# A change to a kernel

A Trainium2 kernel in raw Bass. Each change is traced through the code before it is run; then its result is given, and at the end why.

## The inputs

From the reference program:

~~~python
D_MODEL = 1024
BATCH = 1
SEQ = 512
DEPTH = 2
GRID_W = 64
CTX_LEN = 256
N_MIXERS = 2
D_FF = 4 * D_MODEL
N_MOD = 6
NORM_EPS = 1e-6
MLA_HEADS = 8
MLA_NOPE = 128
MLA_ROPE = 64
MLA_V = 128
MLA_Q_RANK = 384
MLA_KV_RANK = 256
ROPE_BASE = 10000.0
Q_BLOCK = 128
GLA_HEADS = 4
GLA_DK = D_MODEL // 2 // GLA_HEADS
GLA_DV = D_MODEL // GLA_HEADS
GLA_GATE_RANK = 16
GLA_TAU = 16.0
GLA_CHUNK = 64
N_MIXERS_2 = 4
DN_ALPHA = (2.0 * DEPTH) ** 0.25
DN_BETA = (8.0 * DEPTH) ** -0.25
LN_EPS = 1e-5
GDN_HEADS = 8
GDN_DK = D_MODEL // GDN_HEADS
GDN_DV = D_MODEL // GDN_HEADS
GDN_CONV = 4
GDN_CHUNK = 64
RET_HEADS = 4
RET_DK = D_MODEL // RET_HEADS
RET_DV = 2 * D_MODEL // RET_HEADS
RET_CHUNK = 128
RET_ROPE_BASE = 10000.0
GMLP_CHUNK = 128
GMLP_WIDTH = 2 * D_MODEL
GMLP_GROUPS = 8
SB_HEADS = 16
SB_DH = D_MODEL // SB_HEADS
SB_BLOCK = 128
FFN_HIDDEN = ((8 * D_MODEL // 3 + 255) // 256) * 256
FFN_CONV = 3
F32 = jnp.float32
_drawn_inputs = setup_inputs
def setup_inputs(seed=0):
    out = dict(first_inputs(seed))
    for name, value in second_inputs(seed + 1).items():
        if name != "x":
            out[name + "_2"] = value
    return out
def setup_inputs(seed=0):
    import zlib
    import numpy as np
    out = dict(_drawn_inputs(seed))
    spreads = {}
    factors = {'mla_g_q': 8.0,
     'mla_g_kv': 5.35,
     'gla_b_gate': 3.069,
     'gla_g_o': 51.139,
     'cond_b_2': 34.928,
     'ada_b_2': 4.539,
     'ffn_conv_b_2': 8.0,
     'gdn_norm_w_2': 21.352}
    for name, (base, spread) in spreads.items():
        noise = np.random.default_rng([zlib.crc32(name.encode()), seed]).standard_normal(out[name].shape)
        drawn = base * np.exp(spread * noise) if base else spread * noise
        out[name] = jnp.asarray(drawn.astype(out[name].dtype))
    for name, factor in factors.items():
        out[name] = (out[name] * factor).astype(out[name].dtype)
    return out
~~~

## The kernel

This version passes the check below. Parts that the changes do not touch are left out, as marked.

~~~python
import numpy as np
import concourse.bass as bass
from concourse import mybir
from contextlib import ExitStack
ACT = mybir.ActivationFunctionType
ALU = mybir.AluOpType
F32 = mybir.dt.float32
U32 = mybir.dt.uint32
XY = mybir.AxisListType.XY
P = 128
D = 1024
DB = D // P
CTX, SEQ = 256, 512
T = CTX + SEQ
HALF = T // 2
FF = 4096
FFB = FF // P
HID = 2816
HIDB = HID // P
MLA_H, NOPE, ROPE, Q_RANK, KV_RANK = 8, 128, 64, 384, 256
GLA_H, GLA_DV, GATE_RANK = 4, 256, 16
GDN_H = 8
RET_H, RET_DV = 4, 512
ALPHA = (2.0 * 2) ** 0.25
QT, KT = T // P, T // P
# ... lines 26 to 37 left out
]:
    VEC[_name] = (_rows // P, _rows % P, _n)
# ... lines 40 to 47 stand in the diff
    ("gdn_gate", 1, 0, 2), ("gdn_pair", 4, 4, 50), ("gdn_out", 1, 2, 8),
    ("ffn0_up", 11, 2, 2), ("ffn0_down", 4, 2, 2),
# ... lines 50 to 53 left out
_g = _u = 0
for _s, _n, _gi, _ui in STAGES:
# ... lines 56 to 61 stand in the diff
    ("h0", 8), ("cq", 3), ("ckv", 2), ("y0", 8), ("h0m", 8), ("y0m", 8),
    ("h1", 8), ("y1", 8), ("h1m", 8), ("y1m", 8),
# ... lines 64 to 67 left out
class Steps:
    def __init__(self, eng, sem):
        self.eng, self.sem, self.n, self.it, self.per, self.local = eng, sem, 0, None, 0, 0
    def did(self, ins):
        ins.then_inc(self.sem, 1)
        if self.it is None:
            self.n += 1
        else:
            self.local += 1
    def settle(self):
        v = self.n if self.it is None else self.it * self.per + (self.n + self.local)
        self.eng.wait_ge(self.sem, v)
    def enter(self, it, per):
        self.it, self.per, self.local = it, per, 0
    def leave(self, iterations):
        assert self.local == self.per, (self.local, self.per)
        self.n, self.it = self.n + iterations * self.per, None
def first_and_second_block(nc, A, out):
    ctx = ExitStack()
    with ctx:
        def sb(name, shape, dt=F32):
            return ctx.enter_context(nc.sbuf_tensor(name, shape, dt))
        def sem(name):
            return ctx.enter_context(nc.semaphore(name))
        xT = sb("xT", [P, DB, T])
        hT = sb("hT", [P, DB, T])
        arena = sb("arena", [P, FFB * T])
# ... lines 95 to 103 stand in the diff
        sq = sb("sq", [P, 2, T])
        rstd = sb("rstd", [P, T])
# ... lines 106 to 112 left out
        sc = ctx.enter_context(nc.psum_tensor("sc", [P, 2, 2, 512], F32))
# ... lines 114 to 131 left out
        hid2 = carve(HIDB, SEQ)
# ... lines 133 to 138 left out
        krope = carve(2, T)
# ... lines 140 to 202 left out
        r_v = carve(LT, RET_DV)
        r_gate = carve(4, SEQ)
# ... lines 205 to 210 stand in the diff
        lvl_mask = [tab[:, l * P:(l + 1) * P] for l in range(7)]
        causal, last_row, keep128 = tab[:, 896:1024], tab[:, 1024:1152], tab[:, 1152:1664]
        const_in = sem("const_in")
        x_in = sem("x_in")
        gate1_in, ab_in = sem("gate1_in"), sem("ab_in")
        tab_in, rtab_in = sem("tab_in"), sem("rtab_in")
        gate2_in = sem("gate2_in")
        out_done = sem("out_done")
        w_loaded = [sem(f"w_loaded{s}") for s in range(2)]
        w_used = sem("w_used")
        acc_ready = sem("acc_ready")
        acc_free = [sem(f"acc_free{s}") for s in range(2)]
# ... lines 223 to 230 stand in the diff
        n_mul, h_ready = sem("n_mul"), sem("h_ready")
        n_mean, n_cent = sem("n_mean"), sem("n_cent")
        lat_ready, krope_ready = sem("lat_ready"), sem("krope_ready")
        qrope_ready, s_ready = sem("qrope_ready"), sem("s_ready")
        p_max, p_exp, p_ready = sem("p_max"), sem("p_exp"), sem("p_ready")
        relu_free = sem("relu_free")
        gl_ready, gG_ready, gE_ready = sem("gl_ready"), sem("gG_ready"), sem("gE_ready")
        gk_ready, gsq_ready = sem("gk_ready"), sem("gsq_ready")
        g_done = sem("g_done")
        d_rows, d_cols, d_ga, d_gc = sem("d_rows"), sem("d_cols"), sem("d_ga"), sem("d_gc")
        d_masked, d_conv, d_silu = sem("d_masked"), sem("d_conv"), sem("d_silu")
        d_sq, d_std, d_norm, d_diff = sem("d_sq"), sem("d_std"), sem("d_norm"), sem("d_diff")
        d_exp, d_lt, d_lm, d_qe = sem("d_exp"), sem("d_lt"), sem("d_lm"), sem("d_qe")
        d_init, d_rr, d_done, d_glr = sem("d_init"), sem("d_rr"), sem("d_done"), sem("d_glr")
# ... lines 245 to 247 left out
        def unit(stage, j):
            return acc[:, (UNIT0[stage] + j) % 2]
# ... lines 250 to 261 left out
        def emptied(eng, stage, it, j):
            u = UNIT0[stage] + j
            eng.wait_ge(acc_free[u % 2], u // 2 + 1 + it * (UNITS[stage] // 2))
        def claim(eng, stage, it, j):
            u = UNIT0[stage] + j
            if u >= 2:
                eng.wait_ge(acc_free[u % 2], u // 2 + it * (UNITS[stage] // 2))
        def free(ins, stage, j):
            ins.then_inc(acc_free[(UNIT0[stage] + j) % 2], 1)
        def col(name, i):
            t, r, _ = VEC[name]
            return cols[:, t, r + i:r + i + 1]
        def vec(name, i, n):
            t, r, _ = VEC[name]
            return cols[:, t, r + i:r + i + n]
# ... lines 277 to 282 stand in the diff
        vec_sources = [
            ("ada_b", rows2(A["ada_b"])), ("c", rows2(A["c"])), ("c_ctx", rows(A["c_ctx"])), ("c_2", rows2(A["c_2"])),
# ... lines 285 to 295 left out
        def _(sp):
            def slot_free(stage, it, j):
                g = GROUP0[stage] + j
                if g >= 2:
                    sp.wait_ge(w_used, g + it * GROUPS[stage])
                return g % 2
            def load(stage, it, j, src, k, n):
                s = slot_free(stage, it, j)
                dst = wring[s][:, 0:k * n].rearrange("p (k n) -> p k n", k=k)
# ... lines 305 to 318 stand in the diff
                    for j in range(2 * its):
                        load(stage, 0, j, wv[:, :, j * n:(j + 1) * n], k, n)
                    return
# ... lines 322 to 336 stand in the diff
                sp.wait_ge(acc_ready, UNIT0["gla_head"] - UNITS["gla_head"] + 8 + it * UNITS["gla_head"])
                sp.dma_start(gate2[:, :, :], w2[:, :, bass.ds(it * P, P)]).then_inc(gate2_in, 16)
                load("gla_head", it, 0, gq[:, :, bass.ds(it * P, P)], DB, P)
                load("gla_head", it, 1, gk[:, :, bass.ds(it * P, P)], DB, P)
                load("gla_head", it, 2, gv[:, :, bass.ds(it * GLA_DV, GLA_DV)], DB, GLA_DV)
# ... lines 342 to 348 stand in the diff
                    load("gdn_pair", it, j, gi[:, :, bass.ds(it * 256 + j * D, 256)], DB, 256)
            in_columns("gdn_out", A["gdn_w_out_2"], 512, DB)
            def ffn(i):
                up = blocks(A["ffn_up_2"][i])
# ... lines 353 to 359 stand in the diff
                load("ret_head", it, 0, ri[:, :, bass.ds(it * 256, 256)], DB, 256)
                load("ret_head", it, 1, ri[:, :, bass.ds(it * 256 + D, 256)], DB, 256)
# ... lines 362 to 367 left out
            for t in range(LT):
                sp.wait_ge(o_moved, t + 1)
                sp.dma_start(out[0, t * P:(t + 1) * P, :], o_tok[:, t, :]).then_inc(out_done, 16)
            sp.wait_ge(out_done, 16 * LT)
        @block.tensor
        def _(pe):
            def group(stage, it, j, k, n):
                s = loaded(pe, stage, it, j)
                begun[0] = True
                return wring[s][:, 0:k * n].rearrange("p (k n) -> p k n", k=k)
            begun = [False]
            def mm(o, lhsT, rhs, start, stop):
                ins = pe.matmul(o, lhsT, rhs, start=start, stop=stop)
                if begun[0]:
                    ins.then_inc(w_used, 1)
                    begun[0] = False
                return ins
            def linear(u, w, m, x, n, nk, rows=P, at=0):
                for k in range(nk):
                    if n == T:
                        for h in range(2):
                            last = mm(u[at:at + rows, h, 0:HALF], w[:, k, m:m + rows],
                                      x(k)[:, h * HALF:(h + 1) * HALF], k == 0, k == nk - 1)
                    else:
                        last = mm(u[at:at + rows, 0, 0:n], w[:, k, m:m + rows], x(k), k == 0, k == nk - 1)
                return last
            def square_sum(name, n):
                _, b0, nb = NORMS[name]
                for b in range(nb):
                    pe.wait_ge(n_sq, b0 + b + 1)
                    s = sq[:, (b0 + b) % 2]
                    if n == T:
                        for h in range(2):
                            last = pe.matmul(sc[:, 0, h, 0:HALF], ones, s[:, h * HALF:(h + 1) * HALF],
                                             start=b == 0, stop=b == nb - 1)
                    else:
                        last = pe.matmul(sc[:, 0, 0, 0:n], ones, s[:, 0:n], start=b == 0, stop=b == nb - 1)
                    last.then_inc(n_used, 1)
# ... lines 406 to 418 left out
            for b in range(DB):
                if b >= 2:
                    pe.wait_ge(x_moved, b - 1)
                for t in range(QT):
# ... lines 423 to 451 stand in the diff
                if j == 3:
                    w = group("mla_in", 0, 1, DB, KV_RANK + ROPE)
# ... lines 454 to 457 left out
            pe.wait_ge(tab_in, 16)
# ... lines 459 to 465 left out
                      stop=True).then_inc(acc_ready, 1)
# ... lines 467 to 474 stand in the diff
                    claim(pe, S, it, j)
                    linear(unit(S, j), wq, m, lambda k: cq[:, k, :], T, 3).then_inc(acc_ready, 1)
                claim(pe, S, it, 2)
                linear(unit(S, 2), wq, 128, lambda k: cq[:, k, :], T, 3, rows=64)
                linear(unit(S, 2), wq, 320, lambda k: cq[:, k, :], T, 3, rows=64, at=64).then_inc(acc_ready, 1)
                wkv = group(S, it, 1, 2, 512)
                for j, m in ((3, 0), (4, 256)):
                    claim(pe, S, it, j)
                    linear(unit(S, j), wkv, m, lambda k: ckv[:, k, :], T, 2).then_inc(acc_ready, 1)
                wv = wkv.rearrange("p k (h s n) -> p k h s n", h=2, s=2)
# ... lines 485 to 507 left out
                def weigh(n):
                    e, t = n // QT, n % QT
                    nk = 2 if t < 2 else KT
                    pe.wait_ge(p_ready, it * 12 + n + 1)
                    claim(pe, S, it, 10 + 2 * n)
                    for k in range(nk):
# ... lines 514 to 521 stand in the diff
                    last.then_inc(acc_ready, 1)
                scores(0)
                for n in range(2 * QT):
                    if n + 1 < 2 * QT:
                        scores(n + 1)
                    weigh(n)
            def out_proj(stage, x, n, nk, per):
                for j in range(8):
                    if j % per == 0:
                        w = group(stage, 0, j // per, nk, per * P)
                    claim(pe, stage, 0, j)
                    linear(unit(stage, j), w, (j % per) * P, x, n, nk).then_inc(acc_ready, 1)
# ... lines 534 to 540 stand in the diff
                            w = group(up, it, j // 4, DB, 512)
# ... lines 542 to 552 stand in the diff
            mlp(0, T, all_h, lambda k: hid[:, k, :])
# ... lines 554 to 563 left out
            with pe.Fori(0, GLA_H) as it:
# ... lines 565 to 611 left out
                for d in range(2):
                    u = unit(S, 14)[:, d, :]
                    for t in range(LT):
                        a, b = t * P, t * P + 64
                        pe.matmul(u[:, a:a + P], g_kt[:, d, a:a + P], g_qt[:, d, a:a + P], start=True, stop=True)
                        src, dst = (a, b) if d == 0 else (b, a)
# ... lines 618 to 746 left out
                last.then_inc(acc_ready, 1)
# ... lines 748 to 754 stand in the diff
                        claim(pe, up, it, j)
                        for b in range(2):
                            for k in range(DB):
# ... lines 758 to 768 stand in the diff
            ffn(0)
# ... lines 770 to 844 left out
        def _(act):
# ... lines 846 to 860 left out
            def affine(l, q, n, mul0):
                for b in range(DB):
                    act.wait_ge(n_mul, mul0 + b + 1)
                    if n == T:
                        f(hT[:, b, 0:CTX], hT[:, b, 0:CTX], ACT.Identity, scale=dcol[:, l, q, b, 1:2],
                          bias=mod[:, l, 24 * (q // 2) + b, 1:2])
                    f(hT[:, b, CTX:T], hT[:, b, CTX:T], ACT.Identity, scale=dcol[:, l, q, b, 0:1],
                      bias=mod[:, l, 24 * (q // 2) + b, 0:1]).then_inc(h_ready, 1)
            def modulate(l, q, x0):
                for b in range(DB):
                    act.wait_ge(x_ready, x0 + b + 1)
                    f(hT[:, b, CTX:T], xT[:, b, CTX:T], ACT.Identity, scale=dcol[:, l, q, b, 0:1],
                      bias=mod[:, l, 24 * (q // 2) + b, 0:1]).then_inc(h_ready, 1)
            def layer_norm_out(l, i, mul0):
                for b in range(DB):
                    act.wait_ge(n_mul, mul0 + b + 1)
                    f(xT[:, b, CTX:T], xT[:, b, CTX:T], ACT.Identity, scale=col("ln_g_2", (2 * l + i) * DB + b),
                      bias=col("ln_b_2", (2 * l + i) * DB + b)).then_inc(x_ready, 1)
# ... lines 879 to 882 left out
            def const(dst, src, s):
                act.dma_start(dst, src).then_inc(s, 16)
# ... lines 885 to 898 left out
            f(cs[:, :, 1], vec("c_ctx", 0, DB), ACT.Silu).then_inc(c_ready, 1)
# ... lines 900 to 910 stand in the diff
            deviation("h0", T, D)
            act.wait_ge(mod_ready, 1)
# ... lines 913 to 928 left out
            def mlp(i, n):
                up = f"mlp{i}_up"
                with act.Fori(0, 4) as it:
                    for j in range(8):
# ... lines 933 to 935 left out
                        if n == T:
                            ins = f(halves(relu[:, j % 2, :]), u[:, :, 0:HALF], ACT.Relu)
# ... lines 938 to 958 stand in the diff
                st.enter(it, 4)
# ... lines 960 to 963 left out
                act.wait_ge(g_done, it * 1 + 1)
# ... lines 965 to 985 left out
                free(f(rstd[:, 0:SEQ], unit(S, 17)[:, 0, :], ACT.Sqrt, scale=1.0 / GLA_DV, bias=eps[:, 0:1]), S, 17)
# ... lines 987 to 999 stand in the diff
            finished(act, "gdn_gate", 0, 1)
# ... lines 1001 to 1006 left out
            f(sq[0:GDN_H, 0, 0:SEQ], sq[0:GDN_H, 0, 0:SEQ], ACT.Ln, bias=1.0).then_inc(d_ga, 1)
# ... lines 1008 to 1055 left out
            def ffn(i):
                up = f"ffn{i}_up"
                with act.Fori(0, HIDB // 2) as it:
                    finished(act, up, it, 0)
                    act.wait_ge(f_conv, it * 1 + (HIDB // 2 * i + i + 1))
                    free(f(gpad[:, :, 2:SEQ + 2], unit(up, 0), ACT.Copy), up, 0)
                    act.wait_ge(f_conv, it * 1 + (HIDB // 2 * i + i + 2))
                    f(gsilu, gconv, ACT.Silu).then_inc(f_silu, 1)
            layer_norm("gdn_out", "ln0", 0, 0, 32, 32)
            modulate(2, 2, 32)
# ... lines 1066 to 1071 stand in the diff
                finished(act, S, it, 0)
                free(f(r_raw[:, 0], unit(S, 0), ACT.Copy), S, 0)
# ... lines 1074 to 1092 left out
        def _(dve):
            st = Steps(dve, dve_step)
            tt, ts, stt, cp = dve.tensor_tensor, dve.tensor_scalar, dve.scalar_tensor_tensor, dve.tensor_copy
            MUL, ADD, SUB, MIN, MAX = ALU.mult, ALU.add, ALU.subtract, ALU.min, ALU.max
# ... lines 1097 to 1105 left out
            def residual(name, n, l, q):
# ... lines 1107 to 1110 left out
                for b in range(DB):
                    if n == T:
                        stt(xT[:, b, 0:CTX], hT[:, b, 0:CTX], dcol[:, l, q, b, 1:2], xT[:, b, 0:CTX], MUL, ADD)
                    stt(xT[:, b, CTX:T], hT[:, b, CTX:T], dcol[:, l, q, b, 0:1], xT[:, b, CTX:T],
                        MUL, ADD).then_inc(x_ready, 1)
            dve.memset(eps[:, 0:1], 1e-6).then_inc(relu_free, 1)
            dve.memset(eps[:, 1:2], 1e-5 / ALPHA ** 2).then_inc(relu_free, 1)
            dve.wait_ge(vec_turned, 1)
            for t in range(VEC_TILES):
                n = vec_rows[t]
# ... lines 1121 to 1144 stand in the diff
            finished(dve, "mla_in", 0, 5)
            free(cp(halves(kraw[0:64]), unit("mla_in", 5)[0:64, :, 0:HALF]), "mla_in", 5)
            finished(dve, "mla_rope", 0, 0)
            free(cp(halves(qraw), unit("mla_rope", 0)[:, :, 0:HALF]), "mla_rope", 0)
            finished(dve, "mla_rope", 0, 1)
# ... lines 1150 to 1156 stand in the diff
                h = slice(64 * e, 64 * e + 64)
                cp(krope[h, e, 0:CTX], qraw[h, 0:CTX])
                last = tt(krope[h, e, CTX:T], qr[h, CTX:T], ktmp[h, :], ADD)
            last.then_inc(krope_ready, 1)
            for name, x, nb, g in (("cq", cq, 3, "mla_g_q"), ("ckv", ckv, 2, "mla_g_kv")):
                reciprocal_of(name, T)
                for b in range(nb):
                    stt(x[:, b, :], x[:, b, :], col(g, b), rstd[:, :], MUL, MUL).then_inc(lat_ready, 1)
            S = "mla_pair"
            scale = (NOPE + ROPE) ** -0.5
            with dve.Fori(0, MLA_H // 2) as it:
# ... lines 1168 to 1185 left out
                for n in range(2 * QT + 1):
                    e, t, s = n // QT, n % QT, n % 2
                    if n < 2 * QT:
# ... lines 1189 to 1192 left out
                        ts(small[:, s, 1:2], small[:, s, 0:1], -scale, None, MUL).then_inc(p_max, 1)
                    if n:
                        nk = 2 if (n - 1) % QT < 2 else KT
# ... lines 1196 to 1198 left out
                    if n < 2 * QT:
# ... lines 1200 to 1202 left out
                        st.settle()
                        ts(prob[:, s, 0:w], prob[:, s, 0:w], small[:, s, 3:4], None, MUL).then_inc(p_ready, 1)
# ... lines 1205 to 1213 stand in the diff
                    if n == T:
                        ins = cp(halves(hT[:, j, :]), unit(stage, j)[:, :, 0:HALF])
# ... lines 1216 to 1218 left out
            def mlp(i, n):
                up, down = f"mlp{i}_up", f"mlp{i}_down"
                with dve.Fori(0, 4) as it:
                    for j in range(8):
# ... lines 1223 to 1230 stand in the diff
                                     unit(down, j)[:, :, 0:HALF])
# ... lines 1232 to 1237 stand in the diff
            mlp(0, T)
            residual("y0m", T, 0, 3)
# ... lines 1240 to 1243 left out
            dve.memset(g_AT[:, :, :], 0.0).then_inc(g_done, 1)
            dve.wait_ge(g_done, 1)
            dve.wait_ge(tab_in, 32)
# ... lines 1247 to 1355 left out
            with dve.Fori(0, GDN_H // 2) as it:
# ... lines 1357 to 1458 left out
                st.did(stt(d_o, d_o, col("gdn_norm_w", 0), d_Y, MUL, MUL))
# ... lines 1460 to 1476 stand in the diff
                    stt(xT[:, b, CTX:T], sc[:, 0, 1, :], -1.0 / D, xT[:, b, CTX:T], MUL, ADD).then_inc(n_cent, 1)
# ... lines 1478 to 1480 left out
            def ffn(i):
                up = f"ffn{i}_up"
                dve.memset(gpad[:, :, 0:2], 0.0).then_inc(f_conv, 1)
                with dve.Fori(0, HIDB // 2) as it:
# ... lines 1485 to 1502 left out
                    dve.wait_ge(f_silu, it * 1 + (HIDB // 2 * i + 1))
                    finished(dve, up, it, 1)
                    free(tt(hid2[:, bass.ds(it * 2, 2), :], gsilu, unit(up, 1), MUL), up, 1)
                st.leave(HIDB // 2)
# ... lines 1507 to 1513 stand in the diff
            tcos, tsin = r_tab[:, 0, :], r_tab[:, 1, :]
# ... lines 1515 to 1589 left out
    last = np.zeros((P, P), f)
# ... lines 1591 to 1607 left out
def kernel(**inputs):
# ... lines 1609 to 1615 left out
    arrays, A = {}, {}
    for name, a in given.items():
        arrays[f"in_{name}"] = a
        A[name] = nc.dram_tensor(f"in_{name}", a.shape, _mybir.dt.from_np(a.dtype), kind="ExternalInput").ap()
# ... lines 1620 to 1623 left out
~~~

## The check

Each version is built for the chip and then run in the instruction-level simulator with its race detector on. The run must end, and the outputs must be finite and agree with the reference within bounds. A version can fail by a data race, a semaphore race, a deadlock, NaN or inf, wrong values, a read of memory that it has not written, or a refusal by the build. The simulator fills memory that was never written with NaN and refuses most reads of bytes that still belong to an earlier tile. The race detector takes semaphore waits and drains, with what follows from them, as order. Queue order serves between TensorE's matmuls and transposes, except in the row-tile case below; on another engine it does not order a compute instruction's write after an earlier compute instruction's read, whatever the distance. It also counts as data races, when nothing orders them, two engines on one PSUM bank and 32-partition quadrant, reads included; two matmuls from different row tiles of one tiling mode into one bank and quadrant; and two Pool instructions in which different Q7 cores both read or both write the same 16 partitions, the cores being counted from each operand's start partition. A wait on an engine's compute instruction covers its earlier compute instructions. Most reads of SBUF or PSUM bytes last written under another tensor's name are refused, padding included.

## Change 1, to the kernel above

~~~diff
--- before.py
+++ after.py
@@ -40,8 +40,8 @@
     _rows += _n
 VEC_TILES = _rows // P
 STAGES = [
-    ("cond", 1, 2, 0), ("ada0", 6, 2, 0), ("ada1", 6, 2, 0), ("ada2", 6, 2, 0), ("ada3", 6, 2, 0),
-    ("mla_in", 1, 2, 6), ("mla_rope", 1, 0, 2), ("mla_pair", 4, 2, 34), ("mla_out", 1, 2, 8),
+    ("ada", 1, 4, 0),
+    ("mla_in", 1, 2, 6), ("mla_rope", 1, 0, 2), ("mla_pair", 4, 6, 34), ("mla_out", 1, 2, 8),
     ("mlp0_up", 4, 2, 8), ("mlp0_down", 4, 2, 2),
     ("gla_gate", 1, 0, 2), ("gla_head", 4, 4, 18), ("gla_out", 1, 2, 8),
     ("mlp1_up", 4, 2, 8), ("mlp1_down", 4, 2, 2),
@@ -56,6 +56,11 @@
     GROUP0[_s], UNIT0[_s], GROUPS[_s], UNITS[_s] = _g, _u, _gi, _ui
     _g, _u = _g + _n * _gi, _u + _n * _ui
     assert _gi % 2 == 0 and _ui % 2 == 0
+MOD_W = 256
+MOD_Q = DB // 2
+MOD_CHUNKS = 6 * D // MOD_W
+MOD_IT, MOD_UNIT = MOD_CHUNKS // 4, MOD_CHUNKS // 8
+MOD_AT = 512 - 96
 NORMS = {}
 _b = 0
 for _k, (_s, _n) in enumerate([
@@ -95,9 +100,9 @@
         wring = [sb(f"wring{s}", [P, 4096]) for s in range(2)]
         base_tab = sb("base_tab", [P, 2 * P])
         ident, ones = base_tab[:, 0:P], base_tab[:, P:2 * P]
-        tab = sb("tab", [P, 1664])
+        tab = sb("tab", [P, 2048])
         cols = sb("cols", [P, VEC_TILES, P])
-        cs = sb("cs", [P, DB, 4])
+        cs = sb("cs", [P, DB, 3])
         mod = sb("mod", [P, 4, 48, 2])
         dcol = sb("dcol", [P, 4, 4, DB, 2])
         eps = sb("eps", [P, 2])
@@ -205,6 +210,9 @@
         r_s = carve(LT, SEQ)
         r_o = carve(4, SEQ)
         r_out = carve(16, SEQ)
+        mod_w = tab[:, 0:1024].rearrange("p (s k n) -> p s k n", s=2, k=2)
+        mod_acc = tab[:, 1024:2048].rearrange("p (s v n) -> p s v n", s=2, v=2)
+        mod_psum = sc[:, 1, 1, :]
         rot2, dup, rotdup = tab[:, 0:P], tab[0:64, P:2 * P], tab[0:64, 2 * P:3 * P]
         rcos, rsin = tab[:, 384:384 + SEQ], tab[:, 896:896 + SEQ]
         keep64, tri_fb = tab[:, 0:T], tab[:, T:T + 2 * P]
@@ -223,8 +231,11 @@
         dve_step, act_step = sem("dve_step"), sem("act_step")
         vec_turned, cols_ready = sem("vec_turned"), sem("cols_ready")
         x_turned, x_moved = sem("x_turned"), sem("x_moved")
-        c_ready, cond_done, e_ready = sem("c_ready"), sem("cond_done"), sem("e_ready")
+        c_ready, e_ready = sem("c_ready"), sem("e_ready")
         ada_done, mod_ready = sem("ada_done"), sem("mod_ready")
+        mod_loaded = [sem(f"mod_loaded{s}") for s in range(2)]
+        mod_used = [sem(f"mod_used{s}") for s in range(2)]
+        mod_summed = sem("mod_summed")
         x_ready = sem("x_ready")
         n_sq, n_used = sem("n_sq"), sem("n_used")
         n_std = sem("n_std")
@@ -277,6 +288,8 @@
         def dyncol(name, i):
             t, r, _ = VEC[name]
             return cols[:, t, bass.ds(i + r, 1)]
+        def piece(phase, it, i, q, by=1):
+            return by * ((MOD_CHUNKS * phase + i) * (MOD_Q // 2) + q // 2 + 1) + it * (by * MOD_IT * MOD_Q // 2)
         rows = lambda a: a.rearrange("(r p) -> r p", p=P)
         rows2 = lambda a: a.rearrange("l (r p) -> (l r) p", p=P)
         rows3 = lambda a: a.rearrange("l i (r p) -> (l i r) p", p=P)
@@ -305,14 +318,9 @@
                 sp.dma_start(dst, src).then_inc(w_loaded[s], 16)
             def blocks(w):
                 return w.rearrange("(k p) n -> p k n", p=P)
-            cw = blocks(A["cond_w_2"])
-            for j in range(2):
-                load("cond", 0, j, cw[:, :, j * 512:(j + 1) * 512], DB, 512)
-            for l in range(4):
-                aw = blocks(A["ada_w" if l < 2 else "ada_w_2"][l % 2])
-                with sp.Fori(0, 6) as it:
-                    for j in range(2):
-                        load(f"ada{l}", it, j, aw[:, :, bass.ds(it * 1024 + j * 512, 512)], DB, 512)
+            aw = [blocks(A["ada_w" if l < 2 else "ada_w_2"][l % 2]) for l in range(4)]
+            for j in range(4):
+                load("ada", 0, j, aw[0][:, :, j * 512:(j + 1) * 512], DB, 512)
             def in_columns(stage, w, n, k):
                 wv, its = blocks(w), w.shape[1] // n // 2
                 if dict((s, i) for s, i, _, _ in STAGES)[stage] == 1:
@@ -322,15 +330,32 @@
                 with sp.Fori(0, its) as it:
                     for j in range(2):
                         load(stage, it, j, wv[:, :, bass.ds(it * (2 * n) + j * n, n)], k, n)
+            def down(stage, w, k, phase=None):
+                wv = blocks(w)
+                with sp.Fori(0, 4) as it:
+                    for j in range(2):
+                        load(stage, it, j, wv[:, :, bass.ds(it * (2 * P) + j * P, P)], k, P)
+                        if phase is None:
+                            continue
+                        for i in range(j * MOD_UNIT, (j + 1) * MOD_UNIT):
+                            for q in range(MOD_Q):
+                                sp.wait_ge(mod_used[q % 2], piece(phase, it, i, q))
+                                sp.dma_start(mod_w[:, q % 2], aw[phase + 1][:, 2 * q:2 * q + 2, bass.ds(
+                                    it * (MOD_IT * MOD_W) + i * MOD_W, MOD_W)]).then_inc(mod_loaded[q % 2], 16)
             load("mla_in", 0, 0, blocks(A["mla_w_dq"][0]), DB, Q_RANK)
             load("mla_in", 0, 1, blocks(A["mla_w_dkv"][0]), DB, KV_RANK + ROPE)
+            cw = blocks(A["cond_w_2"])
             uq, ukv = blocks(A["mla_w_uq"][0]), blocks(A["mla_w_ukv"][0])
             with sp.Fori(0, MLA_H // 2) as it:
                 load("mla_pair", it, 0, uq[:, :, bass.ds(it * 384, 384)], 3, 384)
                 load("mla_pair", it, 1, ukv[:, :, bass.ds(it * 512, 512)], 2, 512)
+                for j in range(2):
+                    load("mla_pair", it, 2 + j, aw[0][:, :, bass.ds(it * 1024 + 2 * D + j * 512, 512)], DB, 512)
+                for j in range(2):
+                    load("mla_pair", it, 4 + j, cw[:, :, bass.ds(it * 256 + j * P, P)], DB, P)
             in_columns("mla_out", A["mla_w_o"][0], 512, DB)
             in_columns("mlp0_up", A["mlp_w1"][0], 512, DB)
-            in_columns("mlp0_down", A["mlp_w2"][0], P, FFB)
+            down("mlp0_down", A["mlp_w2"][0], FFB, 0)
             gq, gk, gv, gr = (blocks(A[n][0]) for n in ("gla_w_q", "gla_w_k", "gla_w_v", "gla_w_r"))
             w2 = A["gla_w_gate2"][0].rearrange("d r n -> r d n")
             with sp.Fori(0, GLA_H) as it:
@@ -342,7 +367,8 @@
                 load("gla_head", it, 3, gr[:, :, bass.ds(it * GLA_DV, GLA_DV)], DB, GLA_DV)
             in_columns("gla_out", A["gla_w_o"][0], 512, DB)
             in_columns("mlp1_up", A["mlp_w1"][1], 512, DB)
-            in_columns("mlp1_down", A["mlp_w2"][1], P, FFB)
+            sp.wait_ge(g_done, GLA_H + 1)
+            down("mlp1_down", A["mlp_w2"][1], FFB, 1)
             gi = blocks(A["gdn_w_in_2"])
             with sp.Fori(0, GDN_H // 2) as it:
                 for j in range(4):
@@ -353,7 +379,9 @@
                 with sp.Fori(0, HIDB // 2) as it:
                     for j in range(2):
                         load(f"ffn{i}_up", it, j, up[:, :, bass.ds(it * 256 + j * HID, 256)], DB, 256)
-                in_columns(f"ffn{i}_down", A["ffn_down_2"][i], P, HIDB)
+                if i == 0:
+                    sp.wait_ge(d_done, GDN_H // 2 + 1)
+                down(f"ffn{i}_down", A["ffn_down_2"][i], HIDB, 2 if i == 0 else None)
             ffn(0)
             ri = blocks(A["ret_w_in_2"])
             with sp.Fori(0, RET_H) as it:
@@ -423,29 +451,42 @@
                     last = pe.transpose(flat(sc[:, b % 2])[:, t * P:(t + 1) * P],
                                         x_tok[:, t, b * P:(b + 1) * P], ident)
                 last.then_inc(x_turned, 1)
+            square_sum("h0", T)
             pe.wait_ge(c_ready, 1)
-            pe.wait_ge(x_moved, DB)
-            for j in range(2):
-                w = group("cond", 0, j, DB, 512)
+            def modulation(w, m, o, x):
+                for k in range(DB):
+                    last = mm(o, w[:, k, m * P:(m + 1) * P], x(k), k == 0, k == DB - 1)
+                return last
+            for j in range(4):
+                w = group("ada", 0, j, DB, 512)
                 for m in range(4):
-                    for k in range(DB):
-                        last = mm(sc[:, 1, 0, 4 * j + m:4 * j + m + 1], w[:, k, m * P:(m + 1) * P],
-                                  vec("c_2", k, 1), k == 0, k == DB - 1)
-            last.then_inc(cond_done, 1)
-            for l in range(4):
-                if l == 2:
-                    pe.wait_ge(e_ready, 1)
-                first = 2 * (l // 2)
-                with pe.Fori(0, 6) as it:
+                    c = MOD_AT + (4 * j + m) * 2
+                    last = modulation(w, m, mod_psum[:, c:c + 2], lambda k: cs[:, k, 0:2])
+            last.then_inc(ada_done, 1)
+            def mod_sum(phase, it, i, nv):
+                pe.wait_ge(mod_used[1], piece(phase, it, i, MOD_Q - 1) + 1)
+                for b in range(MOD_W // P):
+                    for v in range(nv):
+                        c = MOD_AT + (i * (MOD_W // P) + b) * nv + v
+                        last = pe.matmul(mod_psum[:, bass.ds(it * (MOD_IT * MOD_W // P * nv) + c, 1)],
+                                         mod_acc[:, i % 2, v, b * P:(b + 1) * P], ones[:, 0:1], start=True, stop=True)
+                last.then_inc(mod_summed, 1)
+            def down(stage, n, h, nk, phase=None, nv=1):
+                with pe.Fori(0, 4) as it:
                     for j in range(2):
-                        w = group(f"ada{l}", it, j, DB, 512)
-                        for m in range(4):
-                            for k in range(DB):
-                                last = mm(sc[:, 1, 1, bass.ds(it * 16 + (l * 96 + (4 * j + m) * 2), 2)],
-                                          w[:, k, m * P:(m + 1) * P], cs[:, k, first:first + 2],
-                                          k == 0, k == DB - 1)
-                    last.then_inc(ada_done, 1)
-            square_sum("h0", T)
+                        w = group(stage, it, j, nk, P)
+                        claim(pe, stage, it, j)
+                        for k in range(nk):
+                            if n == T:
+                                for s in range(2):
+                                    last = mm(unit(stage, j)[:, s, 0:HALF], w[:, k, :], h(k)[:, s * HALF:(s + 1) * HALF],
+                                              k == 0, k == nk - 1)
+                            else:
+                                last = mm(unit(stage, j)[:, 0, 0:n], w[:, k, :], h(k), k == 0, k == nk - 1)
+                            if phase is not None and (k + 1) % (nk // MOD_UNIT) == 0 and k + 1 < nk:
+                                i = (k + 1) // (nk // MOD_UNIT) - 1
+                                mod_sum(phase, it, j * MOD_UNIT + i, nv)
+                        last.then_inc(acc_ready, 1)
             pe.wait_ge(h_ready, 8)
             w = group("mla_in", 0, 0, DB, Q_RANK)
             for j in range(6):
@@ -467,8 +508,9 @@
             square_sum("cq", T)
             square_sum("ckv", T)
             pe.wait_ge(lat_ready, 5)
-            pe.wait_ge(krope_ready, 1)
+            pe.wait_ge(krope_ready, 2)
             S = "mla_pair"
+            columns = [None]
             with pe.Fori(0, MLA_H // 2) as it:
                 wq = group(S, it, 0, 3, 384)
                 for j, m in ((0, 0), (1, 192)):
@@ -514,8 +556,15 @@
                         last = pe.transpose(flat(unit(S, 10 + 2 * n))[:, k * P:(k + 1) * P],
                                             prob[:, n % 2, k * P:(k + 1) * P], ident)
                     last.then_inc(acc_ready, 1)
+                    claim(pe, S, it, 11 + 2 * n)
+                    if n < 8:
+                        if n % 4 == 0:
+                            columns[0] = group(S, it, 2 + n // 4, DB, 512)
+                        modulation(columns[0], n % 4, unit(S, 11 + 2 * n)[:, 1, 0:2], lambda k: cs[:, k, 0:2])
+                    elif n < 10:
+                        columns[0] = group(S, it, 4 + n - 8, DB, P)
+                        modulation(columns[0], 0, unit(S, 11 + 2 * n)[:, 1, 0:1], lambda k: vec("c_2", k, 1))
                     emptied(pe, S, it, 10 + 2 * n)
-                    claim(pe, S, it, 11 + 2 * n)
                     for k in range(nk):
                         last = pe.matmul(unit(S, 11 + 2 * n)[:, 0, 0:P], vtok[:, k, e * P:(e + 1) * P],
                                          probT[:, n % 2, k * P:(k + 1) * P], start=k == 0, stop=k == nk - 1)
@@ -534,7 +583,7 @@
             emptied(pe, "mla_pair", 3, 33)
             out_proj("mla_out", lambda k: attn[:, k, :], T, DB, 4)
             def mlp(i, n, x, h):
-                up, down = f"mlp{i}_up", f"mlp{i}_down"
+                up = f"mlp{i}_up"
                 with pe.Fori(0, 4) as it:
                     for j in range(8):
                         if j % 4 == 0:
@@ -542,11 +591,10 @@
                         claim(pe, up, it, j)
                         linear(unit(up, j), w, (j % 4) * P, x, n, DB).then_inc(acc_ready, 1)
                 pe.wait_ge(relu_free, 32 * (i + 1) + 2)
-                with pe.Fori(0, 4) as it:
-                    for j in range(2):
-                        w = group(down, it, j, FFB, P)
-                        claim(pe, down, it, j)
-                        linear(unit(down, j), w, 0, h, n, FFB).then_inc(acc_ready, 1)
+                if i == 0:
+                    pe.wait_ge(mod_ready, 2)
+                    pe.wait_ge(e_ready, 1)
+                down(f"mlp{i}_down", n, h, FFB, i, 2 - i)
             square_sum("y0", T)
             square_sum("h0m", T)
             pe.wait_ge(h_ready, 16)
@@ -748,7 +796,7 @@
             pe.wait_ge(d_done, GDN_H // 2 + 1)
             out_proj("gdn_out", lambda k: d_out[:, k, :], SEQ, DB, 4)
             def ffn(i):
-                up, down = f"ffn{i}_up", f"ffn{i}_down"
+                up = f"ffn{i}_up"
                 with pe.Fori(0, HIDB // 2) as it:
                     for j in range(2):
                         w = group(up, it, j, DB, 256)
@@ -758,11 +806,7 @@
                                 last = mm(unit(up, j)[:, b, :], w[:, k, b * P:(b + 1) * P], seq_h(k), k == 0, k == DB - 1)
                         last.then_inc(acc_ready, 1)
                 emptied(pe, up, HIDB // 2 - 1, 1)
-                with pe.Fori(0, 4) as it:
-                    for j in range(2):
-                        w = group(down, it, j, HIDB, P)
-                        claim(pe, down, it, j)
-                        linear(unit(down, j), w, 0, lambda k: hid2[:, k, :], SEQ, HIDB).then_inc(acc_ready, 1)
+                down(f"ffn{i}_down", SEQ, lambda k: hid2[:, k, :], HIDB, 2 if i == 0 else None)
             mean_sum("gdn_out")
             square_sum("ln0", SEQ)
             pe.wait_ge(h_ready, 48)
@@ -900,11 +944,6 @@
             for b in range(DB):
                 act.wait_ge(x_turned, b + 1)
                 f(xT[:, b, :], flat(sc[:, b % 2])[:, 0:T], ACT.Copy).then_inc(x_moved, 1)
-            act.wait_ge(cond_done, 1)
-            for i in (2, 3):
-                for k in range(DB):
-                    last = f(cs[:, k, i:i + 1], sc[:, 1, 0, k:k + 1], ACT.Silu, bias=col("cond_b", k))
-            last.then_inc(e_ready, 1)
             act.wait_ge(relu_free, 2)
             act.wait_ge(x_moved, DB)
             squares("h0", lambda b: xT[:, b, :], T)
@@ -938,21 +977,28 @@
                         else:
                             ins = f(relu[:, j % 2, 0:n], u[:, 0, 0:n], ACT.Relu)
                         free(ins, up, j)
+            emptied(act, "mla_pair", MLA_H // 2 - 1, 33)
+            for k in range(DB):
+                last = f(cs[:, k, 2:3], cs[:, k, 2:3], ACT.Silu, bias=col("cond_b", k))
+            last.then_inc(e_ready, 1)
             y_all = lambda b: hT[:, b, :]
             y_seq = lambda b: hT[:, b, CTX:T]
             x_all = lambda b: xT[:, b, :]
             x_seq = lambda b: xT[:, b, CTX:T]
             squares("y0", y_all, T, y_at("mla_out"))
             deviation("y0", T, D)
-            const(tab[:, 0:1024], A["tab_gla"], tab_in)
             squares("h0m", x_all, T, x_at(0))
             deviation("h0m", T, D)
+            act.wait_ge(mod_ready, 2)
             affine(0, 2, T, 8)
             mlp(0, T)
             squares("y0m", y_all, T, y_at("mlp0_down"))
             deviation("y0m", T, D)
+            act.wait_ge(mod_summed, 2 + MOD_CHUNKS)
+            const(tab[:, 0:1024], A["tab_gla"], tab_in)
             squares("h1", x_all, T, x_at(8))
             deviation("h1", T, D)
+            act.wait_ge(mod_ready, 3)
             affine(1, 0, T, 16)
             S = "gla_head"
             with act.Fori(0, GLA_H) as it:
@@ -987,13 +1033,15 @@
             st.leave(GLA_H)
             squares("y1", y_seq, SEQ, y_at("gla_out"))
             deviation("y1", SEQ, D)
-            const(tab[:, 0:1664], A["tab_gdn"], tab_in)
             squares("h1m", x_seq, SEQ, x_at(16))
             deviation("h1m", SEQ, D)
             affine(1, 2, SEQ, 24)
             mlp(1, SEQ)
             squares("y1m", y_seq, SEQ, y_at("mlp1_down"))
             deviation("y1m", SEQ, D)
+            act.wait_ge(mod_summed, 2 + 2 * MOD_CHUNKS)
+            const(tab[:, 0:1664], A["tab_gdn"], tab_in)
+            act.wait_ge(mod_ready, 4)
             modulate(2, 0, 24)
             act.wait_ge(ab_in, 48)
             f(a_dt[:, 2:3], a_dt[:, 0:1], ACT.Exp).then_inc(d_ga, 1)
@@ -1066,6 +1114,7 @@
             ffn(0)
             layer_norm("ffn0_down", "ln0f", 0, 1, 40, 40)
             const(r_tab[:, :, :], A["tab_ret"].rearrange("p (a n) -> p a n", a=6), rtab_in)
+            act.wait_ge(mod_ready, 5)
             modulate(3, 0, 40)
             S = "ret_head"
             with act.Fori(0, RET_H) as it:
@@ -1121,24 +1170,48 @@
                 last = cp(cols[:, t, 0:n], flat(acc[:, 0])[:, t * P:t * P + n])
             last.then_inc(cols_ready, 1)
             dve.wait_ge(cols_ready, 1)
-            dve.wait_ge(ada_done, 24)
-            for l in range(4):
-                for v in range(2):
-                    b = vec("ada_b" if l < 2 else "ada_b_2", 48 * (l % 2), 48)
-                    st.did(tt(mod[:, l, :, v], sc[:, 1, 1, 96 * l:96 * (l + 1)].rearrange("p (i v) -> p i v", v=2)[:, :, v],
-                              b, ADD))
-            st.settle()
-            for l in range(4):
+            def modulation(l, i0, i1, nv, src=None):
+                if src is None:
+                    src = mod_psum[:, MOD_AT:MOD_AT + 48 * nv].rearrange("p (i v) -> p i v", v=nv)
+                o = src[:, i0 * DB:i1 * DB]
+                for v in range(nv):
+                    b = vec("ada_b" if l < 2 else "ada_b_2", 48 * (l % 2) + i0 * DB, (i1 - i0) * DB)
+                    st.did(tt(mod[:, l, i0 * DB:i1 * DB, v], o[:, :, v], b, ADD))
+                st.settle()
                 for q, (m, plus) in enumerate(((1, 1.0), (2, 0.0), (4, 1.0), (5, 0.0))):
-                    for v in range(2):
+                    if not i0 <= m < i1:
+                        continue
+                    for v in range(nv):
                         src = mod[:, l, m * DB:(m + 1) * DB, v]
                         if l < 2:
-                            st.did(stt(dcol[:, l, q, :, v], src, plus, vec("norm_g", (4 * l + q) * DB, DB), ADD, MUL))
+                            last = stt(dcol[:, l, q, :, v], src, plus, vec("norm_g", (4 * l + q) * DB, DB), ADD, MUL)
                         else:
-                            st.did(ts(dcol[:, l, q, :, v], src, 1.0, 1.0 if plus else 1.0 / ALPHA, ADD, MUL))
-            st.settle()
-            dve.memset(krope[:, :, :], 0.0).then_inc(mod_ready, 1)
+                            last = ts(dcol[:, l, q, :, v], src, 1.0, 1.0 if plus else 1.0 / ALPHA, ADD, MUL)
+                last.then_inc(mod_ready, 1)
+            def mod_chunk(phase, it, i, vs):
+                dve.wait_ge(mod_summed, MOD_CHUNKS * phase + i + 1 + it * MOD_IT)
+                for q in range(MOD_Q):
+                    s = q % 2
+                    dve.wait_ge(mod_loaded[s], piece(phase, it, i, q, 16))
+                    for kk in range(2):
+                        k = 2 * q + kk
+                        for j, v in enumerate(vs):
+                            a, w = mod_acc[:, i % 2, j, :], mod_w[:, s, kk, :]
+                            if k == 0:
+                                ins = ts(a, w, cs[:, k, v:v + 1], None, MUL)
+                            else:
+                                ins = stt(a, w, cs[:, k, v:v + 1], a, MUL, ADD)
+                            if kk == 1 and j == len(vs) - 1:
+                                ins.then_inc(mod_used[s], 1)
+                            else:
+                                st.did(ins)
+                        st.settle()
+                    dve.wait_ge(mod_used[s], piece(phase, it, i, q) + 1)
             normed("h0", T)
+            dve.memset(krope[:, :, :], 0.0).then_inc(krope_ready, 1)
+            dve.wait_ge(krope_ready, 1)
+            dve.wait_ge(ada_done, 1)
+            modulation(0, 0, 2, 2)
             for j in range(5):
                 finished(dve, "mla_in", 0, j)
                 free(cp(halves(cq[:, j, :] if j < 3 else ckv[:, j - 3, :]), unit("mla_in", j)[:, :, 0:HALF]), "mla_in", j)
@@ -1150,7 +1223,6 @@
             free(tt(ktmp, unit("mla_rope", 1)[:, 0, :], rsin, MUL), "mla_rope", 1)
             emptied(dve, "mla_rope", 0, 0)
             emptied(dve, "mla_rope", 0, 1)
-            dve.wait_ge(mod_ready, 1)
             st.did(tt(qr[:, CTX:T], qraw[:, CTX:T], rcos, MUL))
             st.settle()
             for e in range(2):
@@ -1205,9 +1277,19 @@
                     if n:
                         m, u = n - 1, 11 + 2 * (n - 1)
                         finished(dve, S, it, u)
+                        if m < 8:
+                            cp(mod[:, 0, bass.ds(it * 8 + (2 * DB + m), 1), :], unit(S, u)[:, 1:2, 0:2])
+                        elif m < 10:
+                            cp(cs[:, bass.ds(it * 2 + (m - 8), 1), 2:3], unit(S, u)[:, 1:2, 0:1])
                         free(cp(attn[:, bass.ds(it * 2 + m // QT, 1), (m % QT) * P:(m % QT) * P + P],
                                 unit(S, u)[:, 0:1, 0:P]), S, u)
             st.leave(MLA_H // 2)
+            emptied(dve, S, MLA_H // 2 - 1, 33)
+            modulation(0, 2, 6, 2, mod[:, 0])
+            dve.wait_ge(mod_ready, 2)
+            for s in range(2):
+                dve.memset(mod_w[:, s, 0, 0:1], 0.0).then_inc(mod_used[s], 1)
+                dve.memset(mod_acc[:, s, 0, 0:1], 0.0).then_inc(mod_summed, 1)
             def out_y(stage, n):
                 for j in range(8):
                     finished(dve, stage, 0, j)
@@ -1223,8 +1305,12 @@
                         emptied(dve, up, it, j)
                         r = relu[:, j % 2:j % 2 + 1, 0:n]
                         tt(hid[:, bass.ds(it * 8 + j, 1), 0:n], r, r, MUL).then_inc(relu_free, 1)
+                dve.wait_ge(e_ready, 1)
                 with dve.Fori(0, 4) as it:
+                    st.enter(it, 6 * (12, 4)[i])
                     for j in range(2):
+                        for c in range(j * MOD_UNIT, (j + 1) * MOD_UNIT):
+                            mod_chunk(i, it, c, ((0, 1), (2,))[i])
                         finished(dve, down, it, j)
                         if n == T:
                             ins = cp(hT[:, bass.ds(it * 2 + j, 1), :].rearrange("p a (h n) -> p (a h) n", h=2),
@@ -1232,6 +1318,10 @@
                         else:
                             ins = cp(hT[:, bass.ds(it * 2 + j, 1), CTX:T], unit(down, j)[:, 0:1, :])
                         free(ins, down, j)
+                st.leave(4)
+                dve.wait_ge(mod_summed, 2 + MOD_CHUNKS * (i + 1))
+                modulation(i + 1, 0, 6, 2 - i)
+                dve.wait_ge(mod_ready, 3 + i)
             out_y("mla_out", T)
             residual("y0", T, 0, 1)
             normed("h0m", T)
@@ -1460,17 +1550,26 @@
                 st.settle()
                 tt(d_out[:, bass.ds(it * 2, 2), :], d_o, d_z, MUL).then_inc(d_done, 1)
             st.leave(GDN_H // 2)
-            def add_residual(stage, l, q, loop):
+            def add_residual(stage, l, q, loop, phase=None):
                 if not loop:
                     for j in range(8):
                         finished(dve, stage, 0, j)
                         free(stt(xT[:, j, CTX:T], unit(stage, j)[:, 0, :], dcol[:, l, q, j, 0:1], xT[:, j, CTX:T], MUL, ADD), stage, j)
                     return
                 with dve.Fori(0, 4) as it:
+                    st.enter(it, 6 * 4 if phase else 0)
                     for j in range(2):
+                        if phase:
+                            for c in range(j * MOD_UNIT, (j + 1) * MOD_UNIT):
+                                mod_chunk(phase, it, c, (2,))
                         finished(dve, stage, it, j)
                         x = xT[:, bass.ds(it * 2 + j, 1), CTX:T]
                         free(stt(x, unit(stage, j)[:, 0:1, :], dcol[:, l, q, bass.ds(it * 2 + j, 1), 0], x, MUL, ADD), stage, j)
+                st.leave(4)
+                if phase:
+                    dve.wait_ge(mod_summed, 2 + MOD_CHUNKS * (phase + 1))
+                    modulation(phase + 1, 0, 6, 1)
+                    dve.wait_ge(mod_ready, 3 + phase)
             def layer_norm(name, i):
                 dve.wait_ge(n_mean, i + 1)
                 for b in range(DB):
@@ -1507,7 +1606,7 @@
             add_residual("gdn_out", 2, 1, False)
             layer_norm("ln0", 0)
             ffn(0)
-            add_residual("ffn0_down", 2, 3, True)
+            add_residual("ffn0_down", 2, 3, True, 2)
             layer_norm("ln0f", 1)
             dve.memset(gpad[:, :, 0:2], 0.0).then_inc(r_done, 1)
             dve.wait_ge(rtab_in, 16)
~~~

### Trace

1. Hunks in order.
- STAGES: cond/ada0-3 become "ada" (4 groups); mla_pair goes from 2 to 6 groups.
- MOD_W=256, MOD_Q=4, MOD_CHUNKS=24, MOD_IT=6, MOD_UNIT=3, MOD_AT=416.
- tab 1664→2048, cs 4→3. New views: mod_w (tab 0:1024), mod_acc (tab 1024:2048), mod_psum (sc[:,1,1]).
- Semaphores: cond_done goes; mod_loaded, mod_used and mod_summed come. `piece` gives counts.
- SP: new loads, `down` with 2-block pieces, waits on g_done and d_done.
- PE: h0 square sum first, ada in 4 groups, `mod_sum`, `down`; columns inside `weigh`, with claim(11+2n) moved up.
- ACT: Silu of cs 2 moved; table loads moved; mod_ready waits 2 to 5.
- DVE: `modulation`, `mod_chunk`, copies in the MLA loop, memsets, and Steps counts in the down loops.

2. Does the start lose an order with `pe.wait_ge(x_moved, DB)` gone? PE now runs square_sum("h0"), which waits n_sq. ACT issues those squares after `act.wait_ge(x_moved, DB)`, so all ACT reads of sc precede them. Bank sc[:,1,1] is quiet when ada writes it. The cs and c_2 reads sit behind `pe.wait_ge(c_ready, 1)`.

3. First modulation. ada writes columns 416+(4j+m)*2: 416 to 447, blocks 0..15. DVE waits ada_done 1, reads blocks 0..15 for v=0,1, settles, and writes dcol q=0 (m=1). mod_ready becomes 1. ACT waits on that before affine, and affine(0,0) uses shift blocks 0..7. PE's next work is behind h_ready 8, so PE does not touch the bank during the read. The removed `dve.wait_ge(mod_ready, 1)` also guarded the krope memset; `dve.wait_ge(krope_ready, 1)` replaces it, and PE's count is raised to 2.

4. MLA weights. Per trip the groups are uq, ukv, two ada loads and two cond loads. PE takes group 2 at n=0, 3 at n=4, 4 at n=8, 5 at n=9: the SP order. Loading g waits w_used≥g, so group g-1 has begun and PE has finished g-2. The next trip's group 0 needs 6 begun, which n=9 supplies. Columns 2D+it*1024 match mod index 16+it*8+m, 16..47. cond columns it*256+j*128 match cs index it*2+m-8, 0..7. The lines that use wv are left out; they stand before the score loop.

5. Can moving claim(11+2n) ahead of emptied(10+2n) form a cycle? It needs unit 9+2n free. DVE frees it in its trip n, after p_ready for n, and needs only weigh(n-1). No cycle. The small product goes to half 1 of the unit and the attention product to half 0; both end before acc_ready. DVE copies half 1 before its freeing copy. PE reads cs columns 0:2 while DVE writes column 2: disjoint bytes.

6. After MLA: `emptied(dve, S, 3, 33)` covers the copies into mod before the in-place addition on blocks 16..47. ACT waits the same count before its Silu on cs 2, then e_ready. DVE waits mod_ready 2 on its own instruction before memsetting tab, so its rcos/rsin reads are past. The memsets leave mod_used[s]=1 and mod_summed=2.

7. Slot arithmetic, c = 24*phase+6*it+i. SP waits mod_used[q%2] ≥ 2c+q//2+1.
- c=0,q=0: 1, from the memset. q=2: 2, after one use.
- c=7 (it=1,i=1), q=3: 16; earlier uses are 14+1, plus 1 gives 16.
- phase 2, it=3, i=5: c=71, q=3: 144 = 1+142+1.

DVE waits mod_loaded ≥ 16*(2c+q//2+1), the exact load number. One load per slot is in flight, since the next waits for the use. That matches the Trainium skill's DMA rule that only the full count means all data landed.

8. Is the accumulator chain settled? `st.settle()` stands inside the kk loop; the last kk=1 instruction signals mod_used instead, and `dve.wait_ge(mod_used[s], piece+1)` closes that. Steps per chunk: two vectors 3*4=12, one vector 1*4=4. The per-trip values 6*12 and 6*4 agree with the leave assertion; phase None gives 0 and 0.

9. mod_acc reuse: chunk c waits mod_summed ≥ c+1; after the sum of c-2 it holds 2+(c-1)=c+1. Parity survives trips because 6 is even. PE waits mod_used[1] ≥ 2c+3, which is 1+2(c+1), so the whole chunk is accumulated.

10. Number of sums per unit: nk=32 gives step 10, at 10, 20, 30; nk=22 gives step 7, at 7, 14, 21. Each yields three, all below nk, six per trip. Output columns reach 416+95=511 with two vectors and 463 with one. The open weight group lives in acc and mod_psum in sc; the Trainium skill limits a start flag's clearing to its own bank and quadrants, so the partial sum stands.

11. Deadlock in down? SP loads weight group j, then pieces for j. PE begins j, waits at k=9 for chunk 3j. DVE has ended its up loop and only needs the pieces; chunk 2 needs sum 0, which PE issues without needing a later weight load. SP then reaches load j+1. At the last trip nothing is owed. `sp.wait_ge(g_done, 5)` comes after mlp1_up loads, and the d_done wait after ffn0_up loads, so neither starves its producer.

12. Table overlap. tab_gla loads after mod_summed ≥26: all chunk reads done. SP overwrites it after g_done 5. tab_gdn loads after mod_summed ≥50, which covers mod_acc reads by PE. For phase 2, does DVE overwrite last_row and keep128 early? Its first write waits mod_loaded, whose DMA waited d_done 5. The consumers' tab_in waits in gla and gdn are mostly left out; `dve.wait_ge(tab_in, 32)` still matches the same load order.

13. mod_psum collisions. In phase 0 PE waits mod_ready 2 and e_ready 1, so score readers are done. After each phase DVE reads the bank while PE's norm sums use sc[:,0]; ACT's affine or modulate waits mod_ready 3, 4, 5, and PE's following stage waits h_ready. Vector 1 of layers 2 and 3 is unwritten, but modulate and add_residual read only index 0.

14. Operands: mod_acc and mod_w slices are [128,256]; the DMA source is [128,2,256] at it*1536+i*256, ending at 6144. A [128,128] by ones[:,0:1] matmul is legal fp32 and sums partitions. tab grows by 1536 bytes less 128 for cs; the full total cannot be formed, as lines 106-112 are left out.

15. Weighing: no printed line shows a fault. The riskiest access is DVE and SP reusing tab between table loads. It is closed by the g_done, d_done and mod_summed waits, with the hidden lines and space total as the residue. The forecast is a pass.

Verdict before the run: it passes the check (chance of passing: 80 in 100).

### Result

The version passed the check.

## Why change 1 passed

A near version failed with a data race:

~~~text
PsumBankConflict: PSUM bank conflict (core 0): DVE READ(sc) and the earlier PE WRITE(sc) both use PSUM bank 7, partitions 0-31, and nothing orders them: the earlier instruction is PE instruction #397 and engine DVE is only synchronized with PE instructions through #389.
Prior Instruction I-1514 :  PE Matmult out=[dt.float32@sc_set:R[PE_tmp_1505][[2048, 128], [1, 2]]] in=[dt.float32@cs_set+21:[[24, 128], [1, 2]], dt.float32@wring0_set+3840:[[4096, 128], [1, 128]]] start_tensor_calc=False stop_tensor_calc=True tile_size=(128, 128) tile_position=(0, 0) 
[cut]
~~~

From that version to this one (the hunks that bear on the fault; 4 others are left out):

~~~diff
--- before.py
+++ after.py
@@ -557,6 +557,13 @@
                                             prob[:, n % 2, k * P:(k + 1) * P], ident)
                     last.then_inc(acc_ready, 1)
+                    claim(pe, S, it, 11 + 2 * n)
+                    if n < 8:
+                        if n % 4 == 0:
+                            columns[0] = group(S, it, 2 + n // 4, DB, 512)
+                        modulation(columns[0], n % 4, unit(S, 11 + 2 * n)[:, 1, 0:2], lambda k: cs[:, k, 0:2])
+                    elif n < 10:
+                        columns[0] = group(S, it, 4 + n - 8, DB, P)
+                        modulation(columns[0], 0, unit(S, 11 + 2 * n)[:, 1, 0:1], lambda k: vec("c_2", k, 1))
                     emptied(pe, S, it, 10 + 2 * n)
-                    claim(pe, S, it, 11 + 2 * n)
                     for k in range(nk):
                         last = pe.matmul(unit(S, 11 + 2 * n)[:, 0, 0:P], vtok[:, k, e * P:(e + 1) * P],
@@ -567,15 +574,4 @@
                     if n + 1 < 2 * QT:
                         scores(n + 1)
-                    if n < 8:
-                        if n % 4 == 0:
-                            w = group(S, it, 2 + n // 4, DB, 512)
-                        last = modulation(w, n % 4, mod_psum[:, bass.ds(it * 16 + (MOD_AT + 32 + 2 * n), 2)],
-                                          lambda k: cs[:, k, 0:2])
-                    elif n < 10:
-                        w = group(S, it, 4 + n - 8, DB, P)
-                        last = modulation(w, 0, mod_psum[:, bass.ds(it * 2 + (COND_AT + n - 8), 1)],
-                                          lambda k: vec("c_2", k, 1))
-                        if n == 9:
-                            last.then_inc(ada_done, 1)
                     weigh(n)
             def out_proj(stage, x, n, nk, per):
@@ -1280,9 +1278,13 @@
                         m, u = n - 1, 11 + 2 * (n - 1)
                         finished(dve, S, it, u)
+                        if m < 8:
+                            cp(mod[:, 0, bass.ds(it * 8 + (2 * DB + m), 1), :], unit(S, u)[:, 1:2, 0:2])
+                        elif m < 10:
+                            cp(cs[:, bass.ds(it * 2 + (m - 8), 1), 2:3], unit(S, u)[:, 1:2, 0:1])
                         free(cp(attn[:, bass.ds(it * 2 + m // QT, 1), (m % QT) * P:(m % QT) * P + P],
                                 unit(S, u)[:, 0:1, 0:P]), S, u)
             st.leave(MLA_H // 2)
-            dve.wait_ge(ada_done, 5)
-            modulation(0, 2, 6, 2)
+            emptied(dve, S, MLA_H // 2 - 1, 33)
+            modulation(0, 2, 6, 2, mod[:, 0])
             dve.wait_ge(mod_ready, 2)
             for s in range(2):
~~~

The risky place is the projection columns that PE computes between score tiles inside the `mla_pair` loop. The near version wrote them to `mod_psum`, which is `sc[:,1,1]`, after `scores(n + 1)` and with no wait on DVE.

Its message names a write through a register offset, with `wring0_set+3840` (7\*512 + 2\*128, so k=7, m=2) and `cs_set+21` (k=7). That is `n == 2`. Instruction #397 is eight past #389, exactly the DB=8 matmuls of one column block. DVE was therefore synchronized only up to the matmul before the block, likely the last of `scores(3)`. The reading DVE instruction is likely one on those scores; the score lines are left out. Disjoint columns do not help. The message and the Trainium skill's PSUM page agree that two engines conflict by bank and 32-partition quadrant.

Here the columns go to `unit(S, 11 + 2 * n)[:, 1, 0:2]`, in acc. `claim(pe, S, it, 11 + 2 * n)` now stands before them, so the unit's earlier reader is done. PE signals `acc_ready` only after the attention product. DVE waits `finished(dve, S, it, u)`, then copies the columns ahead of the copy that frees the unit. No PE write to bank 7 is left beside the score reads except the scores' own.

On a chip. No chip run of this version is shown, and a pass in the simulator leaves that open.

The trace in hindsight. The forecast was right. Step 5 decided it: small product in half 1, attention product in half 0, both before `acc_ready`, copied before the free. It treated the moved `claim` as a possible cycle, though, and never said that it keeps PE off a unit still being read. Step 15 put the riskiest access at `tab`, while the near version broke at the score bank.

Step 14 is false: "less 128 for cs". `cs` shrinks from 8\*4 to 8\*3 floats, so 32 bytes per partition.

The pass settles the doubts about the hidden lines of step 12 and the space total of step 14 for the simulator and build only.

To carry over. When extra matmul output is slipped into a pipelined loop, check which engine reads that PSUM bank at that point, whatever the columns. Then check that a claim comes before the first write and that the signal and the freeing copy come after the last.
